# A change to a kernel

A Trainium2 kernel in Tile. Each change is traced through the code before it is run; then its result is given, and at the end why.

## The inputs

From the reference program:

~~~python
D_MODEL = 1024
BATCH = 1
SEQ = 256
DEPTH = 2
EPS = 1e-6
GM_WIDTH = 512
GM_GROUPS = 4
GM_GROUP_DIM = GM_WIDTH // GM_GROUPS
GM_CHUNK = 128
SSM_INNER = 1024
SSM_HEAD_DIM = 64
SSM_HEADS = SSM_INNER // SSM_HEAD_DIM
SSM_GROUPS = 2
SSM_STATE = 128
SSM_CONV = 4
SSM_CONV_DIM = SSM_INNER + 2 * SSM_GROUPS * SSM_STATE
SSM_CHUNK = 128
DA_HEADS = 4
DA_HEAD_DIM = 64
DA_V_DIM = 2 * DA_HEAD_DIM
DA_QK_WIDTH = DA_HEADS * 2 * DA_HEAD_DIM
DA_WIDTH = DA_HEADS * DA_V_DIM
ROPE_DIM = DA_HEAD_DIM // 4
ROPE_THETA = 500000.0
Q_BLOCK = 128
N_BRANCH = 3
IN_SIZES = (GM_WIDTH, GM_WIDTH, SSM_INNER, SSM_CONV_DIM, SSM_HEADS, DA_QK_WIDTH, DA_QK_WIDTH, DA_WIDTH, N_BRANCH * D_MODEL)
IN_DIM = sum(IN_SIZES)
FFN_DIM = 2816
FFN_CONV = 3
kernel_name = 'hybrid_gmlp_ssd_diffattn_block'
_drawn_inputs = setup_inputs
def setup_inputs(seed: int = 0) -> dict:
    key = jax.random.key(seed)
    ks = jax.random.split(key, 32)
    f32 = jnp.float32
    L = DEPTH
    def nrm(k, shape, scale):
        return jax.random.normal(k, shape, f32) * scale
    def gain(k, shape):
        return 1.0 + 0.05 * jax.random.normal(k, shape, f32)
    dt_init = jnp.exp(jax.random.uniform(ks[9], (L, SSM_HEADS), f32, math.log(1e-3), math.log(1e-1)))
    return {
        'x': nrm(ks[0], (BATCH, SEQ, D_MODEL), 1.0),
        'attn_norm_g': gain(ks[1], (L, D_MODEL)),
        'w_in': nrm(ks[2], (L, D_MODEL, IN_DIM), D_MODEL ** -0.5),
        'gm_v_norm_g': gain(ks[3], (L, GM_WIDTH)),
        'gm_w_s': nrm(ks[4], (L, GM_GROUPS, GM_CHUNK, GM_CHUNK), GM_CHUNK ** -0.5),
        'gm_b_s': 1.0 + 0.1 * jax.random.normal(ks[5], (L, GM_GROUPS, GM_CHUNK), f32),
        'ssm_conv_w': nrm(ks[6], (L, SSM_CONV_DIM, SSM_CONV), SSM_CONV ** -0.5),
        'ssm_conv_b': nrm(ks[7], (L, SSM_CONV_DIM), 0.02),
        'ssm_dt_bias': dt_init + jnp.log(-jnp.expm1(-dt_init)),
        'ssm_a_log': jnp.log(jax.random.uniform(ks[10], (L, SSM_HEADS), f32, 1.0, 16.0)),
        'ssm_d': gain(ks[11], (L, SSM_HEADS)),
        'ssm_norm_g': gain(ks[12], (L, SSM_INNER)),
        'da_q_norm_g': gain(ks[13], (L, DA_HEAD_DIM)),
        'da_k_norm_g': gain(ks[14], (L, DA_HEAD_DIM)),
        'da_lambda': nrm(ks[15], (L, 4, DA_HEAD_DIM), 0.1),
        'da_subln_g': gain(ks[16], (L, DA_V_DIM)),
        'w_branch_a': nrm(ks[17], (L, GM_WIDTH, D_MODEL), GM_WIDTH ** -0.5),
        'w_branch_b': nrm(ks[18], (L, SSM_INNER, D_MODEL), SSM_INNER ** -0.5),
        'w_branch_c': nrm(ks[19], (L, DA_WIDTH, D_MODEL), DA_WIDTH ** -0.5),
        'w_out': nrm(ks[20], (L, D_MODEL, D_MODEL), D_MODEL ** -0.5),
        'ffn_norm_g': gain(ks[21], (L, D_MODEL)),
        'ffn_w_up': nrm(ks[22], (L, D_MODEL, 2 * FFN_DIM), D_MODEL ** -0.5),
        'ffn_conv_w': nrm(ks[23], (L, 2 * FFN_DIM, FFN_CONV), FFN_CONV ** -0.5),
        'ffn_conv_b': nrm(ks[24], (L, 2 * FFN_DIM), 0.02),
        'ffn_w_down': nrm(ks[25], (L, FFN_DIM, D_MODEL), FFN_DIM ** -0.5),
    }
def setup_inputs(seed=0):
    import zlib
    import numpy as np
    out = dict(_drawn_inputs(seed))
    spreads = {}
    factors = {'gm_v_norm_g': 4.051,
     'ssm_conv_b': 3.29,
     'da_q_norm_g': 2.686,
     'da_lambda': 6.266,
     'ffn_conv_b': 3.185,
     'ssm_d': 2.742,
     'da_subln_g': 2.711}
    for name, (base, spread) in spreads.items():
        noise = np.random.default_rng([zlib.crc32(name.encode()), seed]).standard_normal(out[name].shape)
        drawn = base * np.exp(spread * noise) if base else spread * noise
        out[name] = jnp.asarray(drawn.astype(out[name].dtype))
    for name, factor in factors.items():
        out[name] = (out[name] * factor).astype(out[name].dtype)
    return out
~~~

## The kernel

This version passes the check below. Parts that the changes do not touch are left out, as marked.

~~~python
import math
from contextlib import ExitStack
import numpy as np
import concourse.bass as bass
import concourse.tile as tile
from concourse import mybir
from concourse._compat import with_exitstack
F32 = mybir.dt.float32
F32R = mybir.dt.float32r
BF16 = mybir.dt.bfloat16
AF = mybir.ActivationFunctionType
ALU = mybir.AluOpType
AX = mybir.AxisListType
PSUM = bass.MemoryType.PSUM
DRAM = bass.MemoryType.DRAM
P = 128
D = 1024
S = 256
L = 2
EPS = 1e-6
FFN = 2816
NFT = FFN // P
HEADS = 16
BLK = 2048
HB = 1024
NS4, NS2, NWB = 18, 7, 5
C_U, C_V, C_Z, C_XBC, C_DT, C_Q, C_K, C_DV, C_G = 0, 512, 1024, 2048, 3584, 3600, 4112, 4624, 5136
R_GMG, R_GMB, R_SSG, R_DTB, R_D, R_QK, R_SUB = 0, 512, 1024, 2048, 2064, 2080, 2208
R_N = 2336
PC_CW, PC_CB, PC_FW, PC_FB = 0, 48, 60, 60 + 6 * NFT
PC_N = PC_FB + 2 * NFT
G_N = 16
K_ID, K_TRI, K_NEG, K_CC, K_SS = 0, 128, 256, 384, 416
K_N = 448
def feat_block(w, c0, c1):
    a = w.reshape(8, P, -1)
    return np.stack([a[:, :, c : c + P].transpose(1, 0, 2) for c in (c0, c1)], 1).reshape(P, BLK)
def tok_blocks(w):
    k, n = w.shape
    a = w.reshape(k // 512, 4, P, n // 512, 512).transpose(3, 0, 2, 1, 4)
    return list(a.reshape(-1, P, BLK))
def out_blocks(w):
    a = w.reshape(2, 4, P, 2, 4, P).transpose(0, 3, 2, 4, 1, 5)
    return list(a.reshape(-1, P, BLK))
def down_blocks(w):
    return list(w.reshape(NFT // 2, 2, P, D).transpose(0, 2, 1, 3).reshape(-1, P, BLK))
def layer_stream(w_in, wa, wb, wc, w_out, w_up, w_down):
    out = []
    for c in (C_Q, C_K, C_DV):
        out += tok_blocks(w_in[:, c : c + 512])
    for j in range(6):
        out.append(feat_block(w_in, C_XBC + 256 * j, C_XBC + 256 * j + P))
    out += tok_blocks(w_in[:, C_Z : C_Z + 1024])
    out += tok_blocks(w_in[:, C_V : C_V + 512])
    for j in range(2):
        out.append(feat_block(w_in, C_U + 256 * j, C_U + 256 * j + P))
    for i, wx in ((0, wa), (2, wc), (1, wb)):
        for n in range(2):
            out += tok_blocks(w_in[:, C_G + 1024 * i + 512 * n : C_G + 1024 * i + 512 * (n + 1)])
            out += tok_blocks(wx[:, 512 * n : 512 * (n + 1)])
    out += out_blocks(w_out)
    up = [feat_block(w_up, P * j, FFN + P * j) for j in range(NFT)]
    down = down_blocks(w_down)
    for kind, j in ffn_order():
        out.append((up if kind == "up" else down)[j])
    return out
def ffn_order():
    order = []
    done = 0
    for j in range(NFT):
        order.append(("up", j))
        if j >= 3 and j % 2 == 1:
            order.append(("down", done))
            done += 1
    while done < NFT // 2:
        order.append(("down", done))
        done += 1
    return order
def bc(ap, n):
    return ap.unsqueeze(len(ap.shape)).to_broadcast([*ap.shape, n])
@with_exitstack
def block_kernel(ctx: ExitStack, tc: tile.TileContext, x, wstream, wdt, rows, prol, pcols, gains, gmw, consts, out):
    nc = tc.nc
    cpool = ctx.enter_context(tc.tile_pool(name="cpool", bufs=1))
    lpool = ctx.enter_context(tc.tile_pool(name="lpool", bufs=1))
    wpool = ctx.enter_context(tc.tile_pool(name="wpool", bufs=3))
    big = ctx.enter_context(tc.tile_pool(name="big", bufs=1))
    sm = ctx.enter_context(tc.tile_pool(name="sm", bufs=2))
    pspool = ctx.enter_context(tc.tile_pool(name="pspool", bufs=8, space=PSUM))
    dpool = ctx.enter_context(tc.tile_pool(name="dpool", bufs=2, space=DRAM))
    def ps(name):
        return pspool.tile([P, 512], F32, tag="ps", name=name)
    def s4(name, shape, dt=F32):
        return big.tile(shape, dt, tag="s4", name=name, bufs=NS4)
    def s2(name, shape, dt=F32):
        return sm.tile(shape, dt, tag="s2", name=name, bufs=NS2)
    x_sb = cpool.tile([P, 8, S], F32, name="x_sb")
    gcol = cpool.tile([P, L * G_N], F32, name="gcol")
    nc.scalar.dma_start(gcol, gains)
    for k in range(4):
        nc.scalar.dma_start(x_sb[:, 2 * k : 2 * k + 2, :], x[:, 2 * k : 2 * k + 2, :])
    cst = cpool.tile([P, K_N], F32, name="cst")
    nc.gpsimd.dma_start(cst, consts)
    ident = cst[:, K_ID : K_ID + P]
    tri = cst[:, K_TRI : K_TRI + P]
    cc = cst[:, K_CC : K_CC + 32].rearrange("p (i d) -> p i d", i=2)
    ssn = cst[:, K_SS : K_SS + 32].rearrange("p (i d) -> p i d", i=2)
    mhalf = cpool.tile([P, 32], F32, name="mhalf")
    nc.gpsimd.memset(mhalf, -0.5)
    ones = cpool.tile([P, 1], F32, name="ones")
    nc.gpsimd.memset(ones, 1.0)
    identb = cpool.tile([P, P], BF16, name="identb")
    negb = cpool.tile([P, P], BF16, name="negb")
    pr = cpool.tile([P, L, 272], F32, name="pr")
    lprod = cpool.tile([P, 2 * L, 64], F32, name="lprod")
    lsum = cpool.tile([P, L, 2], F32, name="lsum")
    lexp = cpool.tile([P, L, 2], F32, name="lexp")
    aneg = cpool.tile([P, L, HEADS], F32, name="aneg")
    neglam = cpool.tile([P, L], F32, name="neglam")
    def prologue():
        nc.vector.tensor_copy(identb, ident)
        nc.vector.tensor_copy(negb, cst[:, K_NEG : K_NEG + P])
        nc.gpsimd.dma_start(pr, prol.rearrange("(o l) f -> o l f", o=1).to_broadcast([P, L, 272]))
        for l in range(L):
            lv = pr[:, l, 0:256].rearrange("p (a b d) -> p a b d", a=2, b=2)
            nc.vector.tensor_tensor(lprod[:, 2 * l : 2 * l + 2, :], lv[:, :, 0, :], lv[:, :, 1, :], op=ALU.mult)
        nc.vector.tensor_reduce(lsum.rearrange("p l a -> p (l a)"), lprod, op=ALU.add, axis=AX.X)
        nc.scalar.activation(lexp, lsum, AF.Exp)
        nc.scalar.activation(aneg, pr[:, :, 256:272], AF.Exp)
        nc.vector.tensor_scalar(aneg, aneg, -1.0, None, op0=ALU.mult)
        nc.vector.tensor_tensor(neglam, lexp[:, :, 1], lexp[:, :, 0], op=ALU.subtract)
        for l in range(L):
            lam_init = 0.8 - 0.6 * math.exp(-0.3 * l)
            nc.vector.tensor_scalar(neglam[:, l : l + 1], neglam[:, l : l + 1], -lam_init, None, op0=ALU.add)
    stream = {"i": 0, "raw": None, "half": 0}
    def next_half():
        i, hf = stream["i"], stream["half"]
        if hf == 0:
            raw = wpool.tile([P, BLK], F32, tag="raw", name=f"raw{i}", bufs=3)
            if i == 0:
                for q in range(2):
                    nc.sync.dma_start(raw[:, q * HB : (q + 1) * HB], wstream[i, :, q * HB : (q + 1) * HB])
            else:
                nc.sync.dma_start(raw, wstream[i])
            stream["raw"] = raw
        src = stream["raw"][:, hf * HB : (hf + 1) * HB]
        hi = wpool.tile([P, HB], F32R, tag="whi", name=f"whi{i}_{hf}", bufs=NWB)
        lo = wpool.tile([P, HB], F32R, tag="wlo", name=f"wlo{i}_{hf}", bufs=NWB)
        nc.scalar.activation(hi, src, AF.Copy)
        nc.vector.tensor_tensor(lo, src, hi.bitcast(F32), op=ALU.subtract)
        if hf == 1:
            stream["i"] += 1
        stream["half"] = 1 - hf
        return hi, lo
    side = []
    def add_side(gen, rate):
        side.append([gen, rate, 0.0])
        return side[-1]
    def tick():
        for e in list(side):
            e[2] += e[1]
            while e[2] >= 1 and e in side:
                e[2] -= 1
                step(e)
    def step(e):
        try:
            next(e[0])
        except StopIteration:
            side.remove(e)
    def finish(e):
        while e in side:
            step(e)
    def mm3(o, a_hi, a_lo, b_hi, b_lo, start, stop):
        nc.tensor.matmul(o, a_hi, b_hi, start=start, stop=False)
        nc.tensor.matmul(o, a_hi, b_lo, start=False, stop=False)
        nc.tensor.matmul(o, a_lo, b_hi, start=False, stop=stop)
    def feat_half(o, h_hi, h_lo):
        whi, wlo = next_half()
        for k in range(8):
            ks = slice(k * P, (k + 1) * P)
            mm3(o, whi[:, ks], wlo[:, ks], h_hi[:, k, :], h_lo[:, k, :], k == 0, k == 7)
        tick()
    def tok_group(name, act, nk, evac, between=None):
        outs = [ps(f"{name}_{i}") for i in range(2)]
        for q in range(nk // 2):
            whi, wlo = next_half()
            for i in range(2):
                for kk in range(2):
                    k = 2 * q + kk
                    cs = slice(kk * 512, (kk + 1) * 512)
                    mm3(outs[i], *act(k, i), whi[:, cs], wlo[:, cs], k == 0, k == nk - 1)
                if k == nk - 1:
                    evac(i, outs[i])
            if between and q == 0:
                between()
            tick()
    def rsqrt_mean(src, n, scale, name):
        r = sm.tile([P, 32], F32, tag="rstd", name=name, bufs=4)
        nc.gpsimd.tensor_scalar(r[:, :n], src, scale, EPS, op0=ALU.mult, op1=ALU.add)
        r2 = sm.tile([P, 32], F32, tag="rstd2", name=name + "p", bufs=6)
        nc.gpsimd.tensor_tensor(r2[:, :n], r[:, :n], mhalf[:, :n], op=ALU.pow)
        return r2
    def split_T(dst_hi, dst_lo, src, scale=1.0):
        nc.scalar.activation(dst_hi, src, AF.Copy, scale=scale)
        if scale == 1.0:
            nc.vector.tensor_tensor(dst_lo, src, dst_hi.bitcast(F32), op=ALU.subtract)
        else:
            nc.vector.scalar_tensor_tensor(
                dst_lo, src, scale, dst_hi.bitcast(F32), op0=ALU.mult, op1=ALU.subtract
            )
    def transpose_split(src, dst, name, nk, scale=1.0):
        for b in range(nk // 4):
            t = ps(f"{name}_t{b}")
            for j in range(4):
                k = 4 * b + j
                nc.tensor.transpose(t[:, j * P : (j + 1) * P], src[:, k * P : (k + 1) * P], ident)
            split_T(*dst(4 * b, 4 * b + 4), t.rearrange("p (k t) -> p k t", k=4), scale)
    def into(hi, lo, i):
        ts = slice(i * P, (i + 1) * P)
        return lambda k0, k1: (hi[:, k0:k1, ts], lo[:, k0:k1, ts])
    def of(hi, lo):
        return lambda k, i: (hi[:, k, i * P : (i + 1) * P], lo[:, k, i * P : (i + 1) * P])
    def scaled_tile(k, g, h_hi, h_lo):
        gk = gcol[:, g + k : g + k + 1]
        nc.scalar.activation(h_hi[:, k, :], x_sb[:, k, :], AF.Identity, scale=gk)
        nc.vector.scalar_tensor_tensor(
            h_lo[:, k, :], x_sb[:, k, :], gk, h_hi[:, k, :].bitcast(F32), op0=ALU.mult, op1=ALU.subtract
        )
    def add_pair(b, o):
        xv = x_sb[:, 2 * b : 2 * b + 2, :]
        nc.vector.tensor_tensor(xv, o.rearrange("p (m t) -> p m t", m=2), xv, op=ALU.add)
    def norm_factors(name):
        t = ps(f"{name}_ss")
        for b in range(4):
            sq = s2(f"{name}_sq{b}", [P, 2, S])
            nc.scalar.activation(sq, x_sb[:, 2 * b : 2 * b + 2, :], AF.Square)
            for i in range(2):
                for kk in range(2):
                    nc.tensor.matmul(
                        t[:, 4 * i + b : 4 * i + b + 1], sq[:, kk, i * P : (i + 1) * P], ones, start=kk == 0, stop=kk == 1
                    )
        ss = sm.tile([P, 2], F32, tag="nss", name=f"{name}_s", bufs=2)
        nc.vector.tensor_reduce(ss, t[:, 0:8].rearrange("p (i b) -> p i b", i=2), op=ALU.add, axis=AX.X)
        r = rsqrt_mean(ss, 2, 1.0 / D, f"{name}_r")
        t2 = ps(f"{name}_rb")
        for i in range(2):
            nc.tensor.matmul(
                t2[:, i * P : (i + 1) * P], r[:, i : i + 1].to_broadcast([P, P]), ident, start=True, stop=True
            )
        row = sm.tile([P, S], F32, tag="rrow", name=f"{name}_row", bufs=1)
        nc.vector.tensor_copy(row, t2[:, 0:S])
        rh = sm.tile([P, 2], F32, tag="rhalf", name=f"{name}_rh", bufs=2)
        nc.vector.tensor_scalar(rh, r[:, 0:2], 0.5, None, op0=ALU.mult)
        return r, rh, row
    def hT_pair(name):
        return (
            big.tile([P, 8, S], F32R, tag="hThi", name=name + "_hi", bufs=1),
            big.tile([P, 8, S], F32R, tag="hTlo", name=name + "_lo", bufs=1),
        )
    hT = hT_pair("h0")
    for k in range(8):
        scaled_tile(k, 0, *hT)
    for l in range(L):
        lam_init = 0.8 - 0.6 * math.exp(-0.3 * l)
        h_hi, h_lo = hT
        h_act = of(h_hi, h_lo)
        nf = {}
        qk = [s4(f"qk{l}_{i}", [P, D]) for i in range(2)]
        va = s4(f"va{l}", [P, 2, 512])
        def evac_qk(c0):
            def f(i, o):
                nc.scalar.activation(qk[i][:, c0 : c0 + 512], o, AF.Identity, scale=nf["r"][:, i : i + 1])
            return f
        def factors():
            nf["r"], nf["rh"], nf["row"] = norm_factors(f"an{l}")
        tok_group(f"q{l}", h_act, 8, evac_qk(0), factors)
        r_in, rh_in, row_in = nf["r"], nf["rh"], nf["row"]
        pc = lpool.tile([P, PC_N], F32, tag="pcols", name=f"pc{l}", bufs=2)
        nc.gpsimd.dma_start(pc, pcols[l])
        rw = lpool.tile([P, R_N], F32, tag="rows", name=f"rows{l}", bufs=1)
        nc.gpsimd.dma_start(rw, rows[l : l + 1, :].to_broadcast([P, R_N]))
        wd = lpool.tile([P, 8, HEADS], F32, tag="wdt", name=f"wdt{l}", bufs=1)
        nc.gpsimd.dma_start(wd, wdt[l])
        gw = lpool.tile([P, 4, P], F32, tag="gmw", name=f"gmw{l}", bufs=1)
        nc.gpsimd.dma_start(gw, gmw[l])
        nc.gpsimd.tensor_tensor(gw, gw, tri.unsqueeze(1).to_broadcast([P, 4, P]), op=ALU.mult)
        if l == 0:
            prologue()
        sub_g = lpool.tile([P, P], F32, tag="subg", name=f"subg{l}", bufs=1)
        nc.vector.tensor_scalar(sub_g, rw[:, R_SUB : R_SUB + P], 1.0 - lam_init, None, op0=ALU.mult)
        wd_hi = lpool.tile([P, 8, HEADS], F32R, tag="wdthi", name=f"wdthi{l}", bufs=1)
        wd_lo = lpool.tile([P, 8, HEADS], F32R, tag="wdtlo", name=f"wdtlo{l}", bufs=1)
        split_T(wd_hi, wd_lo, wd)
        tok_group(f"k{l}", h_act, 8, evac_qk(512))
        tok_group(
            f"va{l}", h_act, 8,
            lambda i, o: nc.scalar.activation(va[:, i, :], o, AF.Identity, scale=r_in[:, i : i + 1]),
        )
        yc_hi = s4(f"ychi{l}", [P, 4, S], F32R)
        yc_lo = s4(f"yclo{l}", [P, 4, S], F32R)
        qkT = []
        def attention_in():
            ssq = sm.tile([P, 32], F32, tag="ssq", name=f"ssq{l}", bufs=1)
            for i in range(2):
                sq = s4(f"sqk{l}_{i}", [P, D])
                nc.scalar.activation(sq, qk[i], AF.Square)
                nc.vector.tensor_reduce(
                    ssq[:, 16 * i : 16 * i + 16], sq.rearrange("p (g d) -> p g d", d=64), op=ALU.add, axis=AX.X
                )
                yield
            r = rsqrt_mean(ssq, 32, 1.0 / 64, f"rqk{l}")
            yield
            qg = rw[:, R_QK : R_QK + P].rearrange("p (a d) -> p a d", a=2)
            for i in range(2):
                v = qk[i].rearrange("p (g d) -> p g d", d=64)
                nc.vector.tensor_tensor(v, v, bc(r[:, 16 * i : 16 * i + 16], 64), op=ALU.mult)
                v4 = qk[i].rearrange("p (a g d) -> p a g d", a=2, d=64)
                nc.vector.tensor_tensor(v4, v4, qg.unsqueeze(2).to_broadcast([P, 2, 8, 64]), op=ALU.mult)
                yield
                ra = sm.tile([P, 16, 16], F32, tag="ropea", name=f"ropea{l}_{i}", bufs=1)
                rb = sm.tile([P, 16, 16], F32, tag="ropeb", name=f"ropeb{l}_{i}", bufs=1)
                nc.vector.tensor_tensor(
                    ra, v[:, :, 0:16], cc[:, i : i + 1, :].to_broadcast([P, 16, 16]), op=ALU.mult
                )
                nc.vector.tensor_tensor(
                    rb[:, :, 0:8], v[:, :, 8:16], ssn[:, i : i + 1, 0:8].to_broadcast([P, 16, 8]), op=ALU.mult
                )
                nc.vector.tensor_tensor(
                    rb[:, :, 8:16], v[:, :, 0:8], ssn[:, i : i + 1, 8:16].to_broadcast([P, 16, 8]), op=ALU.mult
                )
                nc.vector.tensor_tensor(v[:, :, 0:16], ra, rb, op=ALU.add)
                yield
            qT, kT = [s4(f"{nm}{l}", [P, 4, S]) for nm in ("qT", "kT")]
            qkT.extend((qT, kT))
            for b, dst in enumerate((qT, kT)):
                for i in range(2):
                    t = ps(f"qkt{l}_{i}_{b}")
                    for j in range(4):
                        k = 4 * b + j
                        nc.tensor.transpose(t[:, j * P : (j + 1) * P], qk[i][:, k * P : (k + 1) * P], ident)
                    nc.scalar.activation(
                        dst[:, :, i * P : (i + 1) * P], t.rearrange("p (k t) -> p k t", k=4), AF.Copy
                    )
                    yield
        def attention():
# ... lines 346 to 349 left out
            def scores(h):
                sc[h] = []
                for m in range(2):
                    o = ps(f"sc{l}_{h}_{m}")
                    ms = slice(64 * m, 64 * m + 64)
                    for i, (c0, n) in enumerate(spans):
                        nc.tensor.matmul(
                            o[:, c0 : c0 + n], qT[ms, h, i * P : (i + 1) * P], kT[ms, h, 0:n], start=True, stop=False
                        )
                        nc.tensor.matmul(o[:, c0 + n - P : c0 + n], identb, negb, start=False, stop=True)
                    sc[h].append(o)
            def soft(h):
                mx = sm.tile([P, 4], F32, tag="mx", name=f"mx{l}_{h}")
                nmx = sm.tile([P, 4], F32, tag="nmx", name=f"nmx{l}_{h}")
                sums = sm.tile([P, 4], F32, tag="sums", name=f"sums{l}_{h}")
# ... lines 365 to 378 left out
            def combine(h):
                p, sums = pe[h]
                rs = sm.tile([P, 4], F32, tag="rs", name=f"rs{l}_{h}", bufs=4)
                nc.vector.reciprocal(rs, sums)
                cf = sm.tile([P, 2], F32, tag="cf", name=f"cf{l}_{h}")
# ... lines 384 to 393 left out
            def turn(h):
                t = ps(f"wt{l}_{h}")
                for j in range(3):
                    nc.tensor.transpose(t[:, j * P : (j + 1) * P], pe[h][0][0][:, j * P : (j + 1) * P], ident)
                wT[h] = s2(f"wT{l}_{h}", [P, 3, P])
                nc.scalar.activation(wT[h].rearrange("p a b -> p (a b)"), t[:, 0:384], AF.Copy)
            def values(h):
                hs = slice(h * P, (h + 1) * P)
                t = ps(f"po{l}_{h}")
                w = wT[h]
                nc.tensor.matmul(t[:, 0:P], w[:, 0, :], va[:, 0, hs], start=True, stop=True)
                nc.tensor.matmul(t[:, P : 2 * P], w[:, 1, :], va[:, 0, hs], start=True, stop=False)
                nc.tensor.matmul(t[:, P : 2 * P], w[:, 2, :], va[:, 1, hs], start=False, stop=True)
                for i in range(2):
                    nc.vector.tensor_scalar(
                        o_sb[:, i, hs], t[:, i * P : (i + 1) * P], r0[h][:, 2 * i : 2 * i + 1], None, op0=ALU.mult
                    )
# ... lines 411 to 416 left out
            oss = sm.tile([P, 8], F32, tag="oss", name=f"oss{l}", bufs=1)
            for i in range(2):
                osq = s2(f"osq{l}_{i}", [P, 512])
                nc.scalar.activation(osq, o_sb[:, i, :], AF.Square)
                nc.vector.tensor_reduce(
                    oss[:, 4 * i : 4 * i + 4], osq.rearrange("p (h d) -> p h d", h=4), op=ALU.add, axis=AX.X
                )
            r = rsqrt_mean(oss, 8, 1.0 / P, f"ro{l}")
            yield
            for i in range(2):
                ov = o_sb[:, i, :].rearrange("p (h d) -> p h d", h=4)
                nc.vector.tensor_tensor(ov, ov, bc(r[:, 4 * i : 4 * i + 4], P), op=ALU.mult)
                nc.vector.tensor_tensor(ov, ov, sub_g.unsqueeze(1).to_broadcast([P, 4, P]), op=ALU.mult)
            yield
            for i in range(2):
                transpose_split(o_sb[:, i, :], into(yc_hi, yc_lo, i), f"yc{l}_{i}", 4)
                yield
        attn_in = add_side(attention_in(), 1)
        xT = [s4(f"xT{l}_{b}", [P, 4, S]) for b in range(2)]
        bcT = s4(f"bcT{l}", [P, 4, S])
        def conv(u, y, wcol, bcol, taps, pcl):
            nc.scalar.activation(
                y, u, AF.Identity, bias=pcl[:, bcol : bcol + 1], scale=pcl[:, wcol + taps - 1 : wcol + taps]
            )
            for d in range(1, taps):
                w = wcol + taps - 1 - d
                nc.vector.scalar_tensor_tensor(
                    y[:, d:], u[:, : S - d], pcl[:, w : w + 1], y[:, d:], op0=ALU.mult, op1=ALU.add
                )
        def normed(o, row, name):
            u = s2(name, [P, 2, S])
            nc.vector.tensor_tensor(
                u, o.rearrange("p (m t) -> p m t", m=2), row.unsqueeze(1).to_broadcast([P, 2, S]), op=ALU.mult
            )
            return u
        for j in range(6):
            o = ps(f"xbc{l}_{j}")
            for m in range(2):
                feat_half(o[:, m * S : (m + 1) * S], h_hi, h_lo)
            u = normed(o, row_in, f"cu{l}_{j}")
            y = s2(f"cv{l}_{j}", [P, 2, S])
            for m in range(2):
                t = 2 * j + m
                conv(u[:, m, :], y[:, m, :], PC_CW + 4 * t, PC_CB + t, 4, pc)
            dst = (*xT, bcT)[j // 2]
            nc.scalar.activation(dst[:, 2 * (j % 2) : 2 * (j % 2) + 2, :], y, AF.Silu)
        pdt = ps(f"pdt{l}")
        for i in range(2):
            ts = slice(i * P, (i + 1) * P)
            for k in range(8):
                mm3(pdt[:, i * 16 : i * 16 + 16], h_hi[:, k, ts], h_lo[:, k, ts], wd_hi[:, k, :], wd_lo[:, k, :], k == 0, k == 7)
        dtt = sm.tile([P, 2, HEADS], F32, tag="dtt", name=f"dtt{l}", bufs=1)
        dta = sm.tile([P, 2, HEADS], F32, tag="dta", name=f"dta{l}", bufs=1)
        def small(nm):
            return sm.tile([P, 2, HEADS], F32, tag=nm, name=f"{nm}{l}", bufs=1)
# ... lines 472 to 480 left out
        last = sm.tile([P, HEADS], F32, tag="last", name=f"last{l}", bufs=1)
        acum = small("acum")
        def ssd_in():
# ... lines 484 to 496 left out
            btok.append(sm.tile([P, 2, P], F32, tag="btok", name=f"btok{l}", bufs=1))
            nc.scalar.activation(btok[0].rearrange("p g n -> p (g n)"), t[:, 0:S], AF.Copy)
            yield
            for i in range(2):
# ... lines 501 to 504 left out
                m = sm.tile([P, 2, P], F32, tag="cbm", name=f"cbm{l}_{i}", bufs=2)
# ... lines 506 to 510 left out
        def ssd():
# ... lines 512 to 534 left out
            acT = sm.tile([16, S], F32, tag="acT", name=f"acT{l}", bufs=1)
            nc.vector.tensor_copy(acT, pt[0:16, 0:S])
            scratch = dpool.tile([16, S], F32, tag="scr", name=f"scr{l}")
# ... lines 538 to 552 left out
            eac = sm.tile([P, HEADS], F32, tag="eac", name=f"eac{l}", bufs=1)
            nc.scalar.activation(eac, acum[:, 1, :], AF.Exp)
            wend = sm.tile([P, HEADS], F32, tag="wend", name=f"wend{l}", bufs=1)
# ... lines 556 to 588 left out
            for i in range(2):
# ... lines 590 to 609 left out
                acc = sm.tile([P, 1], F32, tag="yacc", name=f"yacc{l}_{i}")
# ... lines 611 to 623 left out
        for n in range(2):
            tok_group(
                f"z{l}_{n}", h_act, 8,
                lambda i, o, n=n: nc.scalar.activation(
                    sz[i][:, 512 * n : 512 * n + 512], o, AF.Silu, scale=r_in[:, i : i + 1]
                ),
            )
        vg = s4(f"vg{l}", [P, 2, 512])
        vacc = sm.tile([P, 2], F32, tag="vacc", name=f"vacc{l}")
        uT = s4(f"uT{l}", [P, 4, S])
        def evac_v(i, o):
            nc.scalar.activation(vg[:, i, :], o, AF.Gelu_apprx_tanh, scale=r_in[:, i : i + 1])
            junk = s2(f"vsq{l}_{i}", [P, 512])
            nc.scalar.activation(junk, vg[:, i, :], AF.Square, accum_out=vacc[:, i : i + 1])
        tok_group(f"gv{l}", h_act, 8, evac_v)
        for j in range(2):
            o = ps(f"u{l}_{j}")
            for m in range(2):
                feat_half(o[:, m * S : (m + 1) * S], h_hi, h_lo)
            u = normed(o, row_in, f"uu{l}_{j}")
            nc.scalar.activation(uT[:, 2 * j : 2 * j + 2, :], u, AF.Gelu_apprx_tanh)
        ya_hi = s4(f"yahi{l}", [P, 4, S], F32R)
        ya_lo = s4(f"yalo{l}", [P, 4, S], F32R)
        def gating():
            r = rsqrt_mean(vacc, 2, 1.0 / 512, f"rv{l}")
            for i in range(2):
                nc.vector.scalar_tensor_tensor(
                    vg[:, i, :], vg[:, i, :], r[:, i : i + 1], rw[:, R_GMG : R_GMG + 512], op0=ALU.mult, op1=ALU.mult
                )
            yield
            for i in range(2):
                t = ps(f"gm{l}_{i}")
                for g in range(4):
                    nc.tensor.matmul(t[:, g * P : (g + 1) * P], vg[:, i, g * P : (g + 1) * P], gw[:, g, :], start=True, stop=True)
                y = s2(f"gmy{l}_{i}", [P, 4, P])
                nc.vector.tensor_tensor(
                    y.rearrange("p g t -> p (g t)"), t, rw[:, R_GMB : R_GMB + 512], op=ALU.add
                )
                ts = slice(i * P, (i + 1) * P)
                nc.vector.tensor_tensor(y, y, uT[:, :, ts], op=ALU.mult)
                split_T(ya_hi[:, :, ts], ya_lo[:, :, ts], y)
                yield
        finish(attn_in)
        finish(ssd_first)
        gate_side = add_side(gating(), 0.5)
        attn = add_side(attention(), 1.6)
        ssd_side = add_side(ssd(), 1.0)
        merged = [s4(f"mg{l}_{i}", [P, D]) for i in range(2)]
        def branch(nm, y_act, nk, first, before, between=None):
            for n in range(2):
                cs = slice(512 * n, 512 * n + 512)
                gt = s4(f"gt{l}_{nm}_{n}", [P, 2, 512])
                tok_group(
                    f"g{l}_{nm}_{n}", h_act, 8,
                    lambda i, o: nc.scalar.activation(gt[:, i, :], o, AF.Tanh, scale=rh_in[:, i : i + 1]),
                )
                def evac(i, o):
                    dst = merged[i][:, cs] if first else gt[:, i, :]
                    nc.vector.scalar_tensor_tensor(dst, gt[:, i, :], 1.0, o, op0=ALU.add, op1=ALU.mult)
                    if not first:
                        nc.vector.tensor_tensor(merged[i][:, cs], merged[i][:, cs], gt[:, i, :], op=ALU.add)
                if n == 0:
                    finish(before)
                tok_group(f"b{l}_{nm}_{n}", y_act, nk, evac, between if n == 1 else None)
        mT = []
        def merged_T(b):
            for i in range(2):
                t = ps(f"mt{l}_{i}_{b}")
                for j in range(4):
                    k = 4 * b + j
                    nc.tensor.transpose(t[:, j * P : (j + 1) * P], merged[i][:, k * P : (k + 1) * P], ident)
                split_T(*into(*mT[b], i)(0, 4), t.rearrange("p (k t) -> p k t", k=4), 0.5)
        def first_merged():
            mT.append([s4(f"m{l}_0{nm}", [P, 4, S], F32R) for nm in ("hi", "lo")])
            merged_T(0)
# ... lines 699 to 724 left out
        def down_tile(k, t, whi, wlo):
            ws = slice(t * P, (t + 1) * P)
            mm3(acc[t // 2][:, (t % 2) * S : (t % 2 + 1) * S], whi[:, ws], wlo[:, ws], *act[k], k + t % 2 == 0, k + t % 2 == NFT)
        for kind, j in ffn_order():
# ... lines 729 to 750 left out
            else:
# ... lines 752 to 754 left out
                for t in range(8):
# ... lines 756 to 760 left out
                    for q in (t - 1, t):
                        if l + 1 < L:
                            scaled_tile(q, (l + 1) * G_N, *hT)
                        else:
                            nc.sync.dma_start(out[q], x_sb[:, q, :])
def shape_constants():
    c = np.zeros((P, K_N), np.float32)
    c[:, K_ID : K_ID + P] = np.eye(P)
    r = np.arange(P)
    c[:, K_TRI : K_TRI + P] = r[:, None] <= r[None, :]
    c[:, K_NEG : K_NEG + P] = np.where(r[None, :] <= r[:, None], 0.0, -3.0e38)
    pos = np.arange(S, dtype=np.float32)
    ex = np.arange(0, 16, 2, dtype=np.float32) / np.float32(16)
    inv = np.float32(1.0) / np.power(np.float32(500000.0), ex, dtype=np.float32)
    ang = (pos[:, None] * inv[None, :]).astype(np.float32).astype(np.float64)
    co = np.cos(ang).astype(np.float32).reshape(2, P, 8).transpose(1, 0, 2)
    si = np.sin(ang).astype(np.float32).reshape(2, P, 8).transpose(1, 0, 2)
# ... lines 778 to 780 left out
def kernel(**inputs):
# ... lines 782 to 784 left out
    def tiles(v, per):
        v = v.reshape(-1, P, per)
        return v.transpose(1, 0, 2).reshape(P, -1)
    def pair(v):
        v = v.reshape(2, NFT, P, -1)
        return v.transpose(2, 1, 0, 3).reshape(P, -1)
# ... lines 791 to 831 left out
    args = [
        nc.dram_tensor(f"in_{n}", v.shape, mybir.dt.from_np(v.dtype), kind="ExternalInput").ap()
        for n, v in arrays.items()
    ]
    args.append(nc.dram_tensor("out_x", (8, P, S), F32, kind="ExternalOutput").ap())
# ... lines 837 to 841 left out
~~~

## The check

Each version is built for the chip and then run in the instruction-level simulator with its race detector on. The run must end, and the outputs must be finite and agree with the reference within bounds. A version can fail by a data race, a semaphore race, a deadlock, NaN or inf, wrong values, a read of memory that it has not written, or a refusal by the build. The simulator fills memory that was never written with NaN and refuses most reads of bytes that still belong to an earlier tile. Tile gives a tile its slot at its first write; tiles of one tag take their slots in the order in which the code first writes them, while other ready work may be reordered; a deadlock over slots is found when the kernel is built.

## Change 1, to the kernel above

~~~diff
--- before.py
+++ after.py
@@ -1,4 +1,5 @@
 import math
+from collections import deque
 from contextlib import ExitStack
 import numpy as np
 import concourse.bass as bass
@@ -23,7 +24,7 @@
 HEADS = 16
 BLK = 2048
 HB = 1024
-NS4, NS2, NWB = 18, 7, 5
+NS4, NS2, NWB, AHEAD = 18, 7, 5, 3
 C_U, C_V, C_Z, C_XBC, C_DT, C_Q, C_K, C_DV, C_G = 0, 512, 1024, 2048, 3584, 3600, 4112, 4624, 5136
 R_GMG, R_GMB, R_SSG, R_DTB, R_D, R_QK, R_SUB = 0, 512, 1024, 2048, 2064, 2080, 2208
 R_N = 2336
@@ -31,7 +32,8 @@
 PC_N = PC_FB + 2 * NFT
 G_N = 16
 K_ID, K_TRI, K_NEG, K_CC, K_SS = 0, 128, 256, 384, 416
-K_N = 448
+K_II = 448
+K_N = 464
 def feat_block(w, c0, c1):
     a = w.reshape(8, P, -1)
     return np.stack([a[:, :, c : c + P].transpose(1, 0, 2) for c in (c0, c1)], 1).reshape(P, BLK)
@@ -46,18 +48,16 @@
     return list(w.reshape(NFT // 2, 2, P, D).transpose(0, 2, 1, 3).reshape(-1, P, BLK))
 def layer_stream(w_in, wa, wb, wc, w_out, w_up, w_down):
     out = []
-    for c in (C_Q, C_K, C_DV):
+    for c in (C_Q, C_K, C_DV, C_V):
         out += tok_blocks(w_in[:, c : c + 512])
+    for j in range(2):
+        out.append(feat_block(w_in, C_U + 256 * j, C_U + 256 * j + P))
     for j in range(6):
         out.append(feat_block(w_in, C_XBC + 256 * j, C_XBC + 256 * j + P))
     out += tok_blocks(w_in[:, C_Z : C_Z + 1024])
-    out += tok_blocks(w_in[:, C_V : C_V + 512])
-    for j in range(2):
-        out.append(feat_block(w_in, C_U + 256 * j, C_U + 256 * j + P))
     for i, wx in ((0, wa), (2, wc), (1, wb)):
-        for n in range(2):
-            out += tok_blocks(w_in[:, C_G + 1024 * i + 512 * n : C_G + 1024 * i + 512 * (n + 1)])
-            out += tok_blocks(wx[:, 512 * n : 512 * (n + 1)])
+        out += tok_blocks(w_in[:, C_G + 1024 * i : C_G + 1024 * (i + 1)])
+        out += tok_blocks(wx)
     out += out_blocks(w_out)
     up = [feat_block(w_up, P * j, FFN + P * j) for j in range(NFT)]
     down = down_blocks(w_down)
@@ -97,10 +97,7 @@
     x_sb = cpool.tile([P, 8, S], F32, name="x_sb")
     gcol = cpool.tile([P, L * G_N], F32, name="gcol")
     nc.scalar.dma_start(gcol, gains)
-    for k in range(4):
-        nc.scalar.dma_start(x_sb[:, 2 * k : 2 * k + 2, :], x[:, 2 * k : 2 * k + 2, :])
     cst = cpool.tile([P, K_N], F32, name="cst")
-    nc.gpsimd.dma_start(cst, consts)
     ident = cst[:, K_ID : K_ID + P]
     tri = cst[:, K_TRI : K_TRI + P]
     cc = cst[:, K_CC : K_CC + 32].rearrange("p (i d) -> p i d", i=2)
@@ -109,6 +106,8 @@
     nc.gpsimd.memset(mhalf, -0.5)
     ones = cpool.tile([P, 1], F32, name="ones")
     nc.gpsimd.memset(ones, 1.0)
+    warm = cpool.tile([P, 1], F32, name="warm")
+    nc.scalar.activation(warm, ones, AF.Gelu_apprx_tanh)
     identb = cpool.tile([P, P], BF16, name="identb")
     negb = cpool.tile([P, P], BF16, name="negb")
     pr = cpool.tile([P, L, 272], F32, name="pr")
@@ -118,9 +117,7 @@
     aneg = cpool.tile([P, L, HEADS], F32, name="aneg")
     neglam = cpool.tile([P, L], F32, name="neglam")
     def prologue():
-        nc.vector.tensor_copy(identb, ident)
-        nc.vector.tensor_copy(negb, cst[:, K_NEG : K_NEG + P])
-        nc.gpsimd.dma_start(pr, prol.rearrange("(o l) f -> o l f", o=1).to_broadcast([P, L, 272]))
+        nc.sync.dma_start(pr, prol.rearrange("(o l) f -> o l f", o=1).to_broadcast([P, L, 272]))
         for l in range(L):
             lv = pr[:, l, 0:256].rearrange("p (a b d) -> p a b d", a=2, b=2)
             nc.vector.tensor_tensor(lprod[:, 2 * l : 2 * l + 2, :], lv[:, :, 0, :], lv[:, :, 1, :], op=ALU.mult)
@@ -132,26 +129,43 @@
         for l in range(L):
             lam_init = 0.8 - 0.6 * math.exp(-0.3 * l)
             nc.vector.tensor_scalar(neglam[:, l : l + 1], neglam[:, l : l + 1], -lam_init, None, op0=ALU.add)
-    stream = {"i": 0, "raw": None, "half": 0}
-    def next_half():
-        i, hf = stream["i"], stream["half"]
+    n_halves = 2 * wstream.shape[0]
+    stream = {"i": 0, "raw": None}
+    ready = deque()
+    def load_half():
+        i, hf = divmod(stream["i"], 2)
+        parts = 1
         if hf == 0:
             raw = wpool.tile([P, BLK], F32, tag="raw", name=f"raw{i}", bufs=3)
             if i == 0:
-                for q in range(2):
-                    nc.sync.dma_start(raw[:, q * HB : (q + 1) * HB], wstream[i, :, q * HB : (q + 1) * HB])
+                for q in range(4):
+                    cs = slice(q * 512, (q + 1) * 512)
+                    nc.sync.dma_start(x_sb[:, 2 * q : 2 * q + 2, :], x[:, 2 * q : 2 * q + 2, :])
+                    nc.sync.dma_start(raw[:, cs], wstream[i, :, cs])
             else:
                 nc.sync.dma_start(raw, wstream[i])
+                if i == 1:
+                    nc.sync.dma_start(cst, consts)
             stream["raw"] = raw
+        if i == 0:
+            parts = 2
         src = stream["raw"][:, hf * HB : (hf + 1) * HB]
         hi = wpool.tile([P, HB], F32R, tag="whi", name=f"whi{i}_{hf}", bufs=NWB)
         lo = wpool.tile([P, HB], F32R, tag="wlo", name=f"wlo{i}_{hf}", bufs=NWB)
-        nc.scalar.activation(hi, src, AF.Copy)
-        nc.vector.tensor_tensor(lo, src, hi.bitcast(F32), op=ALU.subtract)
-        if hf == 1:
-            stream["i"] += 1
-        stream["half"] = 1 - hf
-        return hi, lo
+        for q in range(parts):
+            cs = slice(q * HB // parts, (q + 1) * HB // parts)
+            if i == 0:
+                for k in range(2 * hf + q, 2 * hf + q + 1):
+                    scaled_tile(2 * k, 0, *hT0)
+                    scaled_tile(2 * k + 1, 0, *hT0)
+            nc.scalar.activation(hi[:, cs], src[:, cs], AF.Copy)
+            nc.vector.tensor_tensor(lo[:, cs], src[:, cs], hi[:, cs].bitcast(F32), op=ALU.subtract)
+        stream["i"] += 1
+        ready.append((hi, lo))
+    def next_half():
+        while len(ready) <= AHEAD and stream["i"] < n_halves:
+            load_half()
+        return ready.popleft()
     side = []
     def add_side(gen, rate):
         side.append([gen, rate, 0.0])
@@ -230,17 +244,19 @@
         xv = x_sb[:, 2 * b : 2 * b + 2, :]
         nc.vector.tensor_tensor(xv, o.rearrange("p (m t) -> p m t", m=2), xv, op=ALU.add)
     def norm_factors(name):
-        t = ps(f"{name}_ss")
+        tot = None
         for b in range(4):
             sq = s2(f"{name}_sq{b}", [P, 2, S])
             nc.scalar.activation(sq, x_sb[:, 2 * b : 2 * b + 2, :], AF.Square)
-            for i in range(2):
-                for kk in range(2):
-                    nc.tensor.matmul(
-                        t[:, 4 * i + b : 4 * i + b + 1], sq[:, kk, i * P : (i + 1) * P], ones, start=kk == 0, stop=kk == 1
-                    )
+            if b:
+                nc.vector.tensor_tensor(sq, sq, tot, op=ALU.add)
+            tot = sq
+        t = ps(f"{name}_ss")
+        for i in range(2):
+            for kk in range(2):
+                nc.tensor.matmul(t[:, i : i + 1], tot[:, kk, i * P : (i + 1) * P], ones, start=kk == 0, stop=kk == 1)
         ss = sm.tile([P, 2], F32, tag="nss", name=f"{name}_s", bufs=2)
-        nc.vector.tensor_reduce(ss, t[:, 0:8].rearrange("p (i b) -> p i b", i=2), op=ALU.add, axis=AX.X)
+        nc.vector.tensor_copy(ss, t[:, 0:2])
         r = rsqrt_mean(ss, 2, 1.0 / D, f"{name}_r")
         t2 = ps(f"{name}_rb")
         for i in range(2):
@@ -257,9 +273,7 @@
             big.tile([P, 8, S], F32R, tag="hThi", name=name + "_hi", bufs=1),
             big.tile([P, 8, S], F32R, tag="hTlo", name=name + "_lo", bufs=1),
         )
-    hT = hT_pair("h0")
-    for k in range(8):
-        scaled_tile(k, 0, *hT)
+    hT = hT0 = hT_pair("h0")
     for l in range(L):
         lam_init = 0.8 - 0.6 * math.exp(-0.3 * l)
         h_hi, h_lo = hT
@@ -275,22 +289,18 @@
             nf["r"], nf["rh"], nf["row"] = norm_factors(f"an{l}")
         tok_group(f"q{l}", h_act, 8, evac_qk(0), factors)
         r_in, rh_in, row_in = nf["r"], nf["rh"], nf["row"]
+        if l == 0:
+            nc.vector.tensor_copy(identb, ident)
+            nc.vector.tensor_copy(negb, cst[:, K_NEG : K_NEG + P])
         pc = lpool.tile([P, PC_N], F32, tag="pcols", name=f"pc{l}", bufs=2)
-        nc.gpsimd.dma_start(pc, pcols[l])
+        nc.sync.dma_start(pc, pcols[l])
         rw = lpool.tile([P, R_N], F32, tag="rows", name=f"rows{l}", bufs=1)
-        nc.gpsimd.dma_start(rw, rows[l : l + 1, :].to_broadcast([P, R_N]))
-        wd = lpool.tile([P, 8, HEADS], F32, tag="wdt", name=f"wdt{l}", bufs=1)
-        nc.gpsimd.dma_start(wd, wdt[l])
+        nc.sync.dma_start(rw, rows[l : l + 1, :].to_broadcast([P, R_N]))
         gw = lpool.tile([P, 4, P], F32, tag="gmw", name=f"gmw{l}", bufs=1)
-        nc.gpsimd.dma_start(gw, gmw[l])
+        nc.sync.dma_start(gw, gmw[l])
         nc.gpsimd.tensor_tensor(gw, gw, tri.unsqueeze(1).to_broadcast([P, 4, P]), op=ALU.mult)
-        if l == 0:
-            prologue()
         sub_g = lpool.tile([P, P], F32, tag="subg", name=f"subg{l}", bufs=1)
         nc.vector.tensor_scalar(sub_g, rw[:, R_SUB : R_SUB + P], 1.0 - lam_init, None, op0=ALU.mult)
-        wd_hi = lpool.tile([P, 8, HEADS], F32R, tag="wdthi", name=f"wdthi{l}", bufs=1)
-        wd_lo = lpool.tile([P, 8, HEADS], F32R, tag="wdtlo", name=f"wdtlo{l}", bufs=1)
-        split_T(wd_hi, wd_lo, wd)
         tok_group(f"k{l}", h_act, 8, evac_qk(512))
         tok_group(
             f"va{l}", h_act, 8,
@@ -309,7 +319,8 @@
                 )
                 yield
             r = rsqrt_mean(ssq, 32, 1.0 / 64, f"rqk{l}")
-            yield
+            for _ in range(3):
+                yield
             qg = rw[:, R_QK : R_QK + P].rearrange("p (a d) -> p a d", a=2)
             for i in range(2):
                 v = qk[i].rearrange("p (g d) -> p g d", d=64)
@@ -423,6 +434,7 @@
                 )
             r = rsqrt_mean(oss, 8, 1.0 / P, f"ro{l}")
             yield
+            yield
             for i in range(2):
                 ov = o_sb[:, i, :].rearrange("p (h d) -> p h d", h=4)
                 nc.vector.tensor_tensor(ov, ov, bc(r[:, 4 * i : 4 * i + 4], P), op=ALU.mult)
@@ -432,6 +444,48 @@
                 transpose_split(o_sb[:, i, :], into(yc_hi, yc_lo, i), f"yc{l}_{i}", 4)
                 yield
         attn_in = add_side(attention_in(), 1)
+        def normed(o, row, name):
+            u = s2(name, [P, 2, S])
+            nc.vector.tensor_tensor(
+                u, o.rearrange("p (m t) -> p m t", m=2), row.unsqueeze(1).to_broadcast([P, 2, S]), op=ALU.mult
+            )
+            return u
+        vg = s4(f"vg{l}", [P, 2, 512])
+        vacc = sm.tile([P, 2], F32, tag="vacc", name=f"vacc{l}")
+        uT = s4(f"uT{l}", [P, 4, S])
+        def evac_v(i, o):
+            nc.scalar.activation(vg[:, i, :], o, AF.Gelu_apprx_tanh, scale=r_in[:, i : i + 1])
+            junk = s2(f"vsq{l}_{i}", [P, 512])
+            nc.scalar.activation(junk, vg[:, i, :], AF.Square, accum_out=vacc[:, i : i + 1])
+        tok_group(f"gv{l}", h_act, 8, evac_v)
+        for j in range(2):
+            o = ps(f"u{l}_{j}")
+            for m in range(2):
+                feat_half(o[:, m * S : (m + 1) * S], h_hi, h_lo)
+            u = normed(o, row_in, f"uu{l}_{j}")
+            nc.scalar.activation(uT[:, 2 * j : 2 * j + 2, :], u, AF.Gelu_apprx_tanh)
+        ya_hi = s4(f"yahi{l}", [P, 4, S], F32R)
+        ya_lo = s4(f"yalo{l}", [P, 4, S], F32R)
+        def gating():
+            r = rsqrt_mean(vacc, 2, 1.0 / 512, f"rv{l}")
+            for i in range(2):
+                nc.vector.scalar_tensor_tensor(
+                    vg[:, i, :], vg[:, i, :], r[:, i : i + 1], rw[:, R_GMG : R_GMG + 512], op0=ALU.mult, op1=ALU.mult
+                )
+            yield
+            for i in range(2):
+                t = ps(f"gm{l}_{i}")
+                for g in range(4):
+                    nc.tensor.matmul(t[:, g * P : (g + 1) * P], vg[:, i, g * P : (g + 1) * P], gw[:, g, :], start=True, stop=True)
+                y = s2(f"gmy{l}_{i}", [P, 4, P])
+                nc.vector.tensor_tensor(
+                    y.rearrange("p g t -> p (g t)"), t, rw[:, R_GMB : R_GMB + 512], op=ALU.add
+                )
+                ts = slice(i * P, (i + 1) * P)
+                nc.vector.tensor_tensor(y, y, uT[:, :, ts], op=ALU.mult)
+                split_T(ya_hi[:, :, ts], ya_lo[:, :, ts], y)
+                yield
+        gate_side = add_side(gating(), 0.5)
         xT = [s4(f"xT{l}_{b}", [P, 4, S]) for b in range(2)]
         bcT = s4(f"bcT{l}", [P, 4, S])
         def conv(u, y, wcol, bcol, taps, pcl):
@@ -443,12 +497,6 @@
                 nc.vector.scalar_tensor_tensor(
                     y[:, d:], u[:, : S - d], pcl[:, w : w + 1], y[:, d:], op0=ALU.mult, op1=ALU.add
                 )
-        def normed(o, row, name):
-            u = s2(name, [P, 2, S])
-            nc.vector.tensor_tensor(
-                u, o.rearrange("p (m t) -> p m t", m=2), row.unsqueeze(1).to_broadcast([P, 2, S]), op=ALU.mult
-            )
-            return u
         for j in range(6):
             o = ps(f"xbc{l}_{j}")
             for m in range(2):
@@ -460,11 +508,26 @@
                 conv(u[:, m, :], y[:, m, :], PC_CW + 4 * t, PC_CB + t, 4, pc)
             dst = (*xT, bcT)[j // 2]
             nc.scalar.activation(dst[:, 2 * (j % 2) : 2 * (j % 2) + 2, :], y, AF.Silu)
+        wd = s4(f"wd{l}", [P, 8, P])
+        nc.gpsimd.memset(wd, 0.0)
+        nc.sync.dma_start(wd[:, :, 0:HEADS], wdt[l])
+        ws = s4(f"ws{l}", [P, 8, P], F32R)
+        nc.scalar.activation(ws, wd, AF.Copy)
+        nc.vector.tensor_tensor(
+            ws[:, :, HEADS : 2 * HEADS], wd[:, :, 0:HEADS], ws[:, :, 0:HEADS].bitcast(F32), op=ALU.subtract
+        )
+        pd = ps(f"pd{l}")
+        for k in range(8):
+            for m, part in enumerate((h_hi, h_lo)):
+                nc.tensor.matmul(pd[:, 0:S], ws[:, k, :], part[:, k, :], start=k + m == 0, stop=k + m == 8)
+        dT = sm.tile([2 * HEADS, S], F32, tag="acT", name=f"dT{l}", bufs=1)
+        nc.vector.tensor_copy(dT, pd[0 : 2 * HEADS, 0:S])
         pdt = ps(f"pdt{l}")
         for i in range(2):
-            ts = slice(i * P, (i + 1) * P)
-            for k in range(8):
-                mm3(pdt[:, i * 16 : i * 16 + 16], h_hi[:, k, ts], h_lo[:, k, ts], wd_hi[:, k, :], wd_lo[:, k, :], k == 0, k == 7)
+            nc.tensor.matmul(
+                pdt[:, 16 * i : 16 * i + 16], dT[:, i * P : (i + 1) * P], cst[0 : 2 * HEADS, K_II : K_II + HEADS],
+                start=True, stop=True,
+            )
         dtt = sm.tile([P, 2, HEADS], F32, tag="dtt", name=f"dtt{l}", bufs=1)
         dta = sm.tile([P, 2, HEADS], F32, tag="dta", name=f"dta{l}", bufs=1)
         def small(nm):
@@ -628,62 +691,31 @@
                     sz[i][:, 512 * n : 512 * n + 512], o, AF.Silu, scale=r_in[:, i : i + 1]
                 ),
             )
-        vg = s4(f"vg{l}", [P, 2, 512])
-        vacc = sm.tile([P, 2], F32, tag="vacc", name=f"vacc{l}")
-        uT = s4(f"uT{l}", [P, 4, S])
-        def evac_v(i, o):
-            nc.scalar.activation(vg[:, i, :], o, AF.Gelu_apprx_tanh, scale=r_in[:, i : i + 1])
-            junk = s2(f"vsq{l}_{i}", [P, 512])
-            nc.scalar.activation(junk, vg[:, i, :], AF.Square, accum_out=vacc[:, i : i + 1])
-        tok_group(f"gv{l}", h_act, 8, evac_v)
-        for j in range(2):
-            o = ps(f"u{l}_{j}")
-            for m in range(2):
-                feat_half(o[:, m * S : (m + 1) * S], h_hi, h_lo)
-            u = normed(o, row_in, f"uu{l}_{j}")
-            nc.scalar.activation(uT[:, 2 * j : 2 * j + 2, :], u, AF.Gelu_apprx_tanh)
-        ya_hi = s4(f"yahi{l}", [P, 4, S], F32R)
-        ya_lo = s4(f"yalo{l}", [P, 4, S], F32R)
-        def gating():
-            r = rsqrt_mean(vacc, 2, 1.0 / 512, f"rv{l}")
-            for i in range(2):
-                nc.vector.scalar_tensor_tensor(
-                    vg[:, i, :], vg[:, i, :], r[:, i : i + 1], rw[:, R_GMG : R_GMG + 512], op0=ALU.mult, op1=ALU.mult
-                )
-            yield
-            for i in range(2):
-                t = ps(f"gm{l}_{i}")
-                for g in range(4):
-                    nc.tensor.matmul(t[:, g * P : (g + 1) * P], vg[:, i, g * P : (g + 1) * P], gw[:, g, :], start=True, stop=True)
-                y = s2(f"gmy{l}_{i}", [P, 4, P])
-                nc.vector.tensor_tensor(
-                    y.rearrange("p g t -> p (g t)"), t, rw[:, R_GMB : R_GMB + 512], op=ALU.add
-                )
-                ts = slice(i * P, (i + 1) * P)
-                nc.vector.tensor_tensor(y, y, uT[:, :, ts], op=ALU.mult)
-                split_T(ya_hi[:, :, ts], ya_lo[:, :, ts], y)
-                yield
+        if l == 0:
+            prologue()
         finish(attn_in)
         finish(ssd_first)
-        gate_side = add_side(gating(), 0.5)
         attn = add_side(attention(), 1.6)
         ssd_side = add_side(ssd(), 1.0)
         merged = [s4(f"mg{l}_{i}", [P, D]) for i in range(2)]
         def branch(nm, y_act, nk, first, before, between=None):
+            gts = []
             for n in range(2):
-                cs = slice(512 * n, 512 * n + 512)
                 gt = s4(f"gt{l}_{nm}_{n}", [P, 2, 512])
+                gts.append(gt)
                 tok_group(
                     f"g{l}_{nm}_{n}", h_act, 8,
                     lambda i, o: nc.scalar.activation(gt[:, i, :], o, AF.Tanh, scale=rh_in[:, i : i + 1]),
                 )
+            finish(before)
+            for n in range(2):
+                cs = slice(512 * n, 512 * n + 512)
                 def evac(i, o):
-                    dst = merged[i][:, cs] if first else gt[:, i, :]
-                    nc.vector.scalar_tensor_tensor(dst, gt[:, i, :], 1.0, o, op0=ALU.add, op1=ALU.mult)
+                    g = gts[n][:, i, :]
+                    dst = merged[i][:, cs] if first else g
+                    nc.vector.scalar_tensor_tensor(dst, g, 1.0, o, op0=ALU.add, op1=ALU.mult)
                     if not first:
-                        nc.vector.tensor_tensor(merged[i][:, cs], merged[i][:, cs], gt[:, i, :], op=ALU.add)
-                if n == 0:
-                    finish(before)
+                        nc.vector.tensor_tensor(merged[i][:, cs], merged[i][:, cs], g, op=ALU.add)
                 tok_group(f"b{l}_{nm}_{n}", y_act, nk, evac, between if n == 1 else None)
         mT = []
         def merged_T(b):
@@ -767,6 +799,7 @@
     c = np.zeros((P, K_N), np.float32)
     c[:, K_ID : K_ID + P] = np.eye(P)
     r = np.arange(P)
+    c[: 2 * HEADS, K_II : K_II + HEADS] = np.concatenate([np.eye(HEADS)] * 2)
     c[:, K_TRI : K_TRI + P] = r[:, None] <= r[None, :]
     c[:, K_NEG : K_NEG + P] = np.where(r[None, :] <= r[:, None], 0.0, -3.0e38)
     pos = np.arange(S, dtype=np.float32)
~~~

### Trace

1. The diff in order.
   - Constants: `AHEAD = 3`, `K_II = 448`, `K_N = 464`.
   - `layer_stream`: V and U blocks move ahead of XBC. Each branch streams both gate halves, then both `wx` halves.
   - `x` and `cst` loads move to the sync queue inside `load_half`; a `warm` activation is added.
   - `prologue` loses the `identb`/`negb` copies and is called after the z groups.
   - `next_half` becomes a queue over tags `raw` (3), `whi`/`wlo` (5).
   - `norm_factors` sums squares on Vector, then makes two PSUM columns.
   - `hT0` is scaled inside `load_half`. Small loads go to sync, and `wd_hi`/`wd_lo` go away.
   - `attention_in` and `attention` gain yields. `gv`, `u` and `gating` move before xbc.
   - dt uses `wd`, `ws` (tag s4), `pd`, `dT` (tag acT) and `pdt`.
   - `branch` keeps two `gt` tiles. `shape_constants` fills K_II.

2. Does the stream order match its consumers? The code takes q, k, va, gv (tok, 2 blocks each), u (2 feat blocks), xbc (6), z (4), then per branch gates n=0,1 and `b` n=0,1. `tok_blocks` is n-major, so `tok_blocks(w_in[..1024 cols])` gives 2 blocks for n=0, then 2 for n=1. A `tok_group` with nk=8 takes 4 halves, i.e. 2 blocks. `wx` with 512 rows gives one block per n, matching nk=4. The orders agree.

3. Queue, first call: `len(ready) <= 3` loads halves 0 to 3 and pops 0. Call 1 has 3 ready, loads half 4 (fifth slot), pops 1. Call 2 loads half 5 into half 0's slot; the matmuls on half 0 were already written. A consumer holding two halves n, n+1 sees loads up to n+4, five tiles in all. The partly hidden FFN and output code may hold two; that fits exactly. `raw` with 3 slots is consumed at once by the split: raw3 waits for the splits of raw0, which are earlier. At the end, `stream["i"] < n_halves` stops loading and `popleft` drains the four left. No cycle appears.

4. Is hT0 complete before the first `feat`/`tok` matmul? Half 0: q=0 gives k=0 (tiles 0,1), q=1 gives k=1 (tiles 2,3). Half 1: `range(2, 3)` and `range(3, 4)` give tiles 4 to 7. All eight are written in the first `next_half`, before its matmuls. All four x loads are issued in half 0, and `gcol` is loaded earlier. `hT0` is bound before the call. Every column of `hi` is covered: parts=2 gives 0:512 and 512:1024.

5. Who writes `cst` before it is read? Half 2 has i=1, hf=0 and issues the DMA, still inside the first call. The first `ident` read is in `norm_factors` after q=0. `identb`, `negb` and `tri` reads follow the q group. That closes in program order.

6. `norm_factors`: b=0 leaves sq0; b=1 does sq1 += sq0; after b=3 `tot` holds the sum over four pairs, and kk=0,1 adds the last two. Column i gets all 8 feature tiles, as the former reduction did. At most two or three of seven s2 slots are live. `t[:, 0:2]` is fully written before the copy, and each column's start/stop pair finishes before the next opens, so clearing the bank's written-bits (the Trainium skill's PSUM page) harms nothing.

7. dt path. `wd` is [P,8,128], 4096 bytes, memset whole, then the DMA fills 0:16. `ws` is a copy; columns 16:32 are overwritten by `wd - hi`, the rest are zero. `start=k + m == 0` holds only at k=0,m=0; `stop` at k+m==8 only at k=7,m=1. Sixteen matmuls give rows 0:16 = w_hi·h and 16:32 = w_lo·h. `dT` is [32,256], copied from PSUM by Vector. The second matmul contracts 32 partitions from 0 with two stacked identities: `cst[0:32, 448:464]`, and K_SS ends at 448. The output [128,16] per i equals the old value plus the lo·lo term. Operands match in dtype (F32R with F32R, F32 with F32). `dT` shares one acT slot with `acT`; it is read by `pdt` before `ssd` writes `acT`, and layer 1's comes after layer 0's readers.

8. Names: the layer-level `ts` from the old pdt loop is gone. `gating` and `into` define their own; the printed lines show no other reader. `ws` in `down_tile` is local. `normed`, `vg`, `vacc`, `uT` are now defined before use, and `r_in`, `rw`, `gw` are set earlier.

9. s4 slots, 18. `attention_in` steps: sq tiles at ticks 1 and 2, the rotation from tick 7, transposes at 10 to 13. `gating` steps at xbc ticks 2, 4, 6, 8. Upper bound in xbc: qk 2, va, vg, uT, ya 2, qT, kT, xT 2, bcT = 12. After tick 14 `qk` is free, and vg/uT soon after, so `wd` and `ws` fit: 8 + 2. At the start of branch a the old order could still hold vg and uT with one gt; the new one holds neither but two gts, no more. In branch c and b the second gt adds one slot while the first waits. Is that a cycle? By then `finish(before)` has retired earlier tiles and gates need only h. The ssd tiles are partly left out, so the total cannot be formed, yet the freed vg/uT cover the extra one early on. The first write of `wd`, the memset, needs a free slot, and the count gives one.

10. `branch`: `evac` reads `n` and `cs` late, but is called within its own iteration, so `gts[n]` is right. The gate lambda likewise sees its own `gt`. `finish(gate_side)` precedes the `ya` reads.

11. `prologue` now follows the z groups. `neglam` is presumably read in `combine`, which runs in `attention`, added afterwards. Who reads `aneg`? Its readers are in left-out lines of the dt block, `ssd_in` or `ssd`. `ssd` is added after `prologue` and, since `acT` is made there from `pt`, the cumulative decay plausibly forms there. The visible parts of `ssd_in` make `btok` and `cbm`, which need no decay. Should the dt block itself read `aneg`, that would be an unwritten read in layer 0; no printed line shows it.

12. Space: three 512-byte `wd` tiles leave, 64 bytes plus `warm` arrive; growth is negative. The `warm` activation reads `ones` after its memset.

13. Weighing: no printed line yields a fault. The riskiest new access is a read of `aneg` before the moved `prologue`; for `ssd` it is closed by `ssd_side = add_side(ssd(), 1.0)` standing after the call. Next is the five-slot weight queue, closed by `len(ready) <= AHEAD`. The forecast is a pass, with remaining doubt on hidden readers and s4 occupancy.

Verdict before the run: it passes the check (chance of passing: 77 in 100).

### Result

The version passed the check.

## Why change 1 passed

A near version read memory that it had not written, or went out of bounds:

~~~text
RuntimeError: Attempt to read data for sbuf tensor cst_78 (id: 8) accessed memory that's uninitialized
~~~

From that version to this one:

~~~diff
--- before.py
+++ after.py
@@ -145,4 +145,6 @@
             else:
                 nc.sync.dma_start(raw, wstream[i])
+                if i == 1:
+                    nc.sync.dma_start(cst, consts)
             stream["raw"] = raw
         if i == 0:
@@ -289,5 +291,4 @@
         r_in, rh_in, row_in = nf["r"], nf["rh"], nf["row"]
         if l == 0:
-            nc.sync.dma_start(cst, consts)
             nc.vector.tensor_copy(identb, ident)
             nc.vector.tensor_copy(negb, cst[:, K_NEG : K_NEG + P])
~~~

The easiest place to break is the load of `cst`. The change drops the early `nc.gpsimd.dma_start(cst, consts)` and puts the load inside `load_half`, under `if i == 1:`.

The first reader comes early. In layer 0, `tok_group(f"q{l}", h_act, 8, evac_qk(0), factors)` calls `between()` at q == 0. That runs `norm_factors`, whose matmul into `t2` takes `ident`, a slice of `cst`.

The first `next_half` loops `while len(ready) <= AHEAD`, so with `AHEAD` 3 it loads halves 0 to 3. Half 2 gives `divmod(2, 2)` = (1, 0), so `i == 1` and `hf == 0`. The DMA into `cst` is therefore written in the code before the first weight matmul and before `norm_factors`. Tile then makes the reader wait for it.

The near version issued the same DMA only after `r_in, rh_in, row_in = ...`, when the whole q group had been traced. Its message names `cst_78` as uninitialized. The message does not name the reader; the `ident` matmul in `norm_factors` is the likely one, the first printed read. The deciding rule is from the check's description: memory never written may as a rule not be read. Tile orders a read after writes that precede it in the code, not after later ones.

The trace in hindsight. The deciding step is 5. It places the `cst` DMA at half 2, inside the first call, and the first `ident` read in `norm_factors`; the near version's message confirms that this placement matters. Step 13 nevertheless ranked `aneg` and the weight queue as the riskiest, not `cst`.

One sentence of step 9 is false as an answer for the second `gt`: "By then `finish(before)` has retired earlier tiles". In the new `branch`, both gate groups, and so both `gt` tiles, come before that branch's own `finish(before)`; of the `finish(before)` calls, only those of earlier branches have run by then.

Step 3 guessed that hidden code holds two halves. Step 9 could not form the slot total. Step 10's order of `finish` before the `ya` reads rests on calls that are left out. Step 11 guessed who reads `neglam` and `aneg`. The pass settles these doubts for the build and the simulator: no slot deadlock, and no unwritten read of `aneg`. A chip was not run.

To carry over. When a constant's load is moved into a lazy prefetch routine, find the first read, including reads inside callbacks such as `between`, and count which call of the routine issues the load.
